# A change to a kernel

A Trainium2 kernel in Tile. Each change is traced through the code before it is run; then its result is given, and at the end why.

## The inputs

From the reference program:

~~~python
D_MODEL = 1024
BATCH = 1
SEQ = 1024
DEPTH = 2
CTX_LEN = 256
GRID_W = 64
D_MIX = D_MODEL
D_SSD = D_MIX // 2
SSD_HEAD_DIM = 64
SSD_HEADS = D_SSD // SSD_HEAD_DIM
SSD_GROUPS = 2
SSD_HPG = SSD_HEADS // SSD_GROUPS
SSD_STATE = 128
SSD_CONV = 3
SSD_CHUNK = 128
D_S5 = D_MIX - D_SSD
S5_CH = 16
S5_GROUPS = D_S5 // S5_CH
S5_STATE = 64
FFN_CONV = 3
D_FF = 2816
XBC_DIM = D_SSD + 2 * SSD_GROUPS * SSD_STATE
D_PROJ = D_SSD + XBC_DIM + 2 * SSD_HEADS + D_S5
NORM_EPS = 1e-6
kernel_name = 'hybrid_bidir_ssd_s5_flow_block'
~~~

The reference program's inputs, by name, type and shape:

~~~text
x: float32 [1, 1024, 1024]
c: float32 [1, 1024]
ctx: float32 [1, 256, 1024]
c_ctx: float32 [1024]
w_ada: float32 [2, 1024, 6144]
b_ada: float32 [2, 6144]
g_pre_mix: float32 [2, 1024]
g_post_mix: float32 [2, 1024]
g_pre_ffn: float32 [2, 1024]
g_post_ffn: float32 [2, 1024]
w_in: float32 [2, 1024, 2064]
ssd_conv_w: float32 [2, 3, 1024]
ssd_conv_b: float32 [2, 1024]
ssd_dt_bias: float32 [2, 2, 8]
ssd_a_log: float32 [2, 2, 8]
ssd_d: float32 [2, 8]
ssd_norm_g: float32 [2, 512]
s5_a_re: float32 [2, 2, 32, 64]
s5_a_im: float32 [2, 2, 32, 64]
s5_log_dt: float32 [2, 2, 32]
s5_b_re: float32 [2, 32, 64, 16]
s5_b_im: float32 [2, 32, 64, 16]
s5_c_re: float32 [2, 32, 16, 64]
s5_c_im: float32 [2, 32, 16, 64]
s5_d: float32 [2, 512]
s5_glu_w: float32 [2, 512, 512]
s5_glu_b: float32 [2, 512]
w_out: float32 [2, 1024, 1024]
ffn_w_up: float32 [2, 1024, 5632]
ffn_conv_w: float32 [2, 3, 5632]
ffn_conv_b: float32 [2, 5632]
ffn_w_down: float32 [2, 2816, 1024]
~~~

## The kernel

This version passes the check below. Parts that the changes do not touch are left out, as marked.

~~~python
import itertools
import math
from contextlib import ExitStack
import concourse.bass as bass
import concourse.tile as tile
from concourse import mybir
from concourse._compat import with_exitstack
F32 = mybir.dt.float32
F32R = mybir.dt.float32r
I32 = mybir.dt.int32
AF = mybir.ActivationFunctionType
OP = mybir.AluOpType
AX = mybir.AxisListType
P = 128
D = 1024
KT = D // P
SEQ = 1024
CTX = 256
TOK = SEQ + CTX
DEPTH = 2
NCH = TOK // P
NG = 32
GP = 16
# ... lines 24 to 27 left out
CA = TOK // 8 + GAP
# ... lines 29 to 34 left out
def dap(t, offset, dims):
    return bass.AP(tensor=t.tensor, offset=t.offset + offset, ap=[list(d) for d in dims])
class Queue:
    def __init__(self, kern, eng):
        self.kern, self.eng, self.last = kern, eng, None
    def __getattr__(self, name):
        f = getattr(self.eng, name)
        def call(*a, **k):
            i = f(*a, **k)
            if self.last is not None:
                self.kern.order(i, self.last)
            self.tail = i
            return i
        return call
class Ahead:
    def __init__(self, todo):
        self.todo, self.ready = list(todo), []
    def fetch(self):
        if self.todo:
            self.ready.append(self.todo.pop(0)())
    def __call__(self, fetch=True):
        if not self.ready:
            self.fetch()
        w = self.ready.pop(0)
# ... lines 59 to 100 stand in the diff
        self.dff = I["ffn_w_down"].shape[1]
        self.pe, self.sp = Queue(self, tc.nc.tensor), Queue(self, tc.nc.sync)
        self.bg, self.fg, self.late, self.flags, self.fgn, self.ytb = [], [], [], set(), 1, 2
        self.hold = None
        self.pause = False
    def pools(self):
        tc, ctx = self.tc, self.ctx
        self.const = ctx.enter_context(tc.tile_pool(name="const", bufs=1))
        self.par = ctx.enter_context(tc.tile_pool(name="par", bufs=2))
        self.tiny = ctx.enter_context(tc.tile_pool(name="tiny", bufs=1))
        self.wp = ctx.enter_context(tc.tile_pool(name="wp", bufs=2))
        self.act = ctx.enter_context(tc.tile_pool(name="act", bufs=1))
        self.units, self.unit_of = list(range(33)), {}
        self.psm = ctx.enter_context(tc.tile_pool(name="psm", bufs=4, space=bass.MemoryType.PSUM))
        self.pss = ctx.enter_context(tc.tile_pool(name="pss", bufs=4, space=bass.MemoryType.PSUM))
        self.dram = ctx.enter_context(tc.tile_pool(name="dram", bufs=1, space=bass.MemoryType.DRAM))
    def pool(self, name, bufs=1, **kw):
        return self.tc.tile_pool(name=name, bufs=bufs, reuse_waits="tile", **kw)
    def tick(self, n=1):
        for _ in range(n):
            late, self.late = self.late, []
            for k, f in late:
                if k:
                    self.late.append((k - 1, f))
                else:
                    f()
            for _ in range(self.fgn):
                while self.fg and next(self.fg[0], StopIteration) is StopIteration:
                    self.fg.pop(0)
            while self.bg and not self.pause:
                it = self.bg.pop(0)
                if next(it, StopIteration) is not StopIteration:
                    self.bg.append(it)
                    break
# ... lines 135 to 144 left out
    def flag(self, name, it):
        self.flags.add(name)
        def run():
            yield from it
            self.flags.discard(name)
        return run()
    def psum(self, name="ps"):
        return self.pss.tile([P, 512], F32, name=name, tag="ps")
# ... lines 153 to 169 left out
    def vexp(self, out, x, shape, pool=None):
# ... lines 171 to 186 left out
        s1, s2 = mk("ve_s1", I32), mk("ve_s2", I32)
# ... lines 188 to 190 left out
        v.tensor_scalar(s1, h, 127.0, 8388608.0, op0=OP.add, op1=OP.mult)
        v.tensor_scalar(s2, k, 127.0, 8388608.0, op0=OP.add, op1=OP.mult)
        v.scalar_tensor_tensor(q, q, 1.0, s1.bitcast(F32), op0=OP.add, op1=OP.mult)
        v.tensor_tensor(out, q, s2.bitcast(F32), op=OP.mult)
# ... lines 195 to 232 left out
    def s5_tables(self, l, pool, pa):
        nc, I = self.nc, self.I
        v = nc.vector
        lam = self.par.tile([P, 2, 3, 32], F32, name="lam", bufs=1)
        pw = pool.tile([P, 2, 9, 32], F32, name="pw")
# ... lines 238 to 240 left out
        if True:
            if True:
# ... lines 243 to 253 left out
                step = pa.tile([32, 2], F32, name="step")
# ... lines 255 to 298 left out
                fr = pa.tile([P, 2, 32], F32, name="fr")
# ... lines 300 to 320 left out
        T = dict(lam=lam, wt=self.dram.tile([P, GP, 2, 2, P], F32, name=f"wt{l}"),
                 ct=self.dram.tile([P, NG, 3 * P], F32, name=f"ct{l}"))
        self.T[l] = T
# ... lines 324 to 329 left out
    def s5_tabw(self, l, T, par, pool, engs, G=2, nb=2, lag=0):
        nc = self.nc
        pw, nC, bb, dcol = par
        def put(w, e, d):
            for i in range(0, G, 2):
                ps = self.psum()
                for g in range(2):
                    for j in range(2):
                        self.pe.transpose(ps[:, (2 * g + j) * P:(2 * g + j + 1) * P],
                                          w[j][:, i + g].rearrange("p k c -> p (k c)"), self.ident)
                ws = pool.tile([P, 2, 2 * P], F32, name="ws", bufs=3 if lag else 1)
                nc.scalar.copy(ws.rearrange("p g n -> p (g n)"), ps)
                g0 = G * e + i
                self.defer(1, lambda ws=ws, g0=g0: self.sp.dma_start(
                    T["wt"][:, g0:g0 + 2, d].rearrange("p g j n -> p g (j n)"), ws))
# ... lines 345 to 355 left out
    def s5_tabc(self, l, T, par, pool, engs, G=2, nb=2, lag=0):
        nc, v = self.nc, self.nc.vector
        pw, nC, bb, dcol = par
# ... lines 359 to 414 left out
        for _ in range(4 + 4 * lag):
# ... lines 416 to 419 left out
    def s5_inputs(self, T, X, ut, pool):
        nc = self.nc
        nxt = None
        for i in range(9):
            cur, nxt = nxt, []
            if i < 8:
# ... lines 426 to 428 left out
                for g in (2 * i, 2 * i + 1):
                    W = pool.tile([P, 2, 2, P], F32, name="tabW", bufs=3)
# ... lines 431 to 457 left out
        t = pool.tile([P, 2, 4, n], F32, name="sp")
# ... lines 459 to 492 left out
        tail = self.sp.tail
# ... lines 494 to 498 left out
    def s5_out(self, T, ut, xh, yd, pool, c0=0):
# ... lines 500 to 522 left out
            ps = self.psm.tile([P, 512], F32, name="mm")
# ... lines 524 to 538 left out
        nc, I, par = self.nc, self.I, self.par
        v = nc.vector
        pr = self.prs[l] = {}
        rows = par.tile([P, P], F32, name="rows", tag="rows", bufs=3)
        segs = [("b_ada", 48), ("g_pre_mix", 8), ("g_post_mix", 8), ("g_pre_ffn", 8), ("g_post_ffn", 8),
                ("ssd_conv_w", 24), ("ssd_conv_b", 8), ("s5_glu_b", 4), ("ssd_norm_g", 4)]
# ... lines 545 to 551 left out
        ps = self.psum()
# ... lines 553 to 557 left out
        nt = 2 * self.dff // P
        n = 2 * nt
        fc = par.tile([P, 4 * nt], F32, name="fcols")
        fr = [par.tile([P, P], F32, name="frows", tag="rows", bufs=3) for _ in range(2)]
# ... lines 562 to 587 left out
        ps = self.psum()
# ... lines 589 to 593 left out
    def ada(self, l, pr, blocks, n1, ahead, gap=0):
        nc, v = self.nc, self.nc.vector
        if "ada" not in pr:
            pr["ada"] = self.par.tile([P, 48, 2], F32, name="ada")
        w = self.I["w_ada"]
        nb = len(blocks)
        todo = [(i, k) for i in range(nb) for k in range(0, KT, n1)]
        raws, ps = {}, None
        for n in range(len(todo) + ahead):
            if n < len(todo):
                i, k = todo[n]
                if n1 == 1:
                    raw = self.unit(512).unsqueeze(1)
                else:
                    raw = self.wp.tile([P, n1, 512], F32, name="adaw", bufs=1)
# ... lines 609 to 611 left out
            if n >= ahead:
                i, k0 = todo[n - ahead]
                raw = raws.pop(n - ahead)
# ... lines 615 to 627 left out
        ps = self.psum()
# ... lines 629 to 632 left out
        v.tensor_tensor(b4(pr["ada"]), ps[:, :4 * m].rearrange("p (j i r) -> p i j r", j=4, r=2),
                        b4(pr["b_ada"].unsqueeze(2)).to_broadcast([P, nb, 4, 2]), op=OP.add)
    def modvec(self, pr, which, k0=0, k1=KT):
# ... lines 636 to 650 left out
    def split(self, src, nk, n=P, eng=None):
        nc = self.nc
        raw = self.wp.tile([P, KT * P], F32, name="raw")
        hi = self.wp.tile([P, KT * P], F32R, name="whi")
        lo = self.wp.tile([P, KT * P], F32R, name="wlo")
        m = nk * n
        self.sp.last = nc.sync.dma_start(raw[:, :m].rearrange("p (k n) -> p k n", n=n), src)
# ... lines 658 to 661 left out
    def mm3(self, ps, w, a, sl, first=True, last=True):
        mm = self.nc.tensor.matmul
        whi, wlo = w
        for k, (ahi, alo) in enumerate(a):
            mm(ps, whi[:, k], ahi[:, sl], start=first and k == 0, stop=False)
            mm(ps, whi[:, k], alo[:, sl], start=False, stop=False)
            i = mm(ps, wlo[:, k], ahi[:, sl], start=False, stop=last and k == len(a) - 1)
        self.pe.last = i
    def unit(self, n, dt=F32):
        i = self.units.pop(0)
        u = self.act.tile([P, UN], F32, name="unit", tag=f"unit{i}")[:, :n]
        self.unit_of[u.tensor.name] = i
        return u if dt is F32 else u.bitcast(dt)
    def free(self, *ts):
        for t in ts:
            u = self.unit_of.pop(t.tensor.name, None)
            if u is not None:
                self.units.append(u)
    def stats(self, xs, n, pool, bufs=3):
        nc, v = self.nc, self.nc.vector
        tmp = lambda name: pool.tile([P, n], F32, name=name, tag="nt", bufs=bufs)
        acc = tmp("sq")
# ... lines 684 to 688 left out
    def sqsum(self, acc, x, first, tmp):
        if first:
            self.nc.scalar.activation(acc, x, AF.Square)
        else:
            sq = tmp("sqk")
            self.nc.scalar.activation(sq, x, AF.Square)
            self.nc.vector.tensor_tensor(acc, acc, sq, op=OP.add)
    def rsums(self, acc, n, cnt):
        nt = n // P
        ps = self.psum()
# ... lines 699 to 703 left out
    def rms(self, acc, n, cnt):
        nt = n // P
# ... lines 706 to 714 left out
    def segs(self, t0, n):
        c = max(0, min(CTX - t0, n))
        return [(slice(a, b), r) for a, b, r in ((0, c, 1), (c, n, 0)) if a < b]
    def prenorm(self, xs, blk, R, A, B, out, pool, eng=None):
        for k in range(KT):
            out.append(self.split_act(self.normed(xs, k, blk, R, A, B, pool), blk[1], eng))
            yield
# ... lines 722 to 726 left out
    def affine(self, t, x, k, blk, R, A, B):
        t0, n, _ = blk
        self.nc.vector.tensor_tensor(t, x, R, op=OP.mult)
        for sl, r in self.segs(t0, n):
            self.nc.scalar.activation(t[:, sl], t[:, sl], AF.Identity, bias=B[:, k, r:r + 1], scale=A[:, k, r:r + 1])
    def halves(self, src, n, out, pool):
        h = n // 2
        v, g = self.nc.vector, self.nc.gpsimd
        lo, hi = slice(0, h), slice(h, n)
        out += [[] for _ in range(7)]
        for k in range(KT // 2):
            b1, b2 = src(k), src(k + 4)
            t12, t34 = self.unit(n), self.unit(n)
            t1, t2, t3, t4 = t12[:, lo], t12[:, hi], t34[:, lo], t34[:, hi]
            v.tensor_tensor(t1, b1[:, hi], b1[:, lo], op=OP.subtract)
            v.tensor_tensor(t3, b2[:, hi], b1[:, hi], op=OP.subtract)
            v.tensor_tensor(t2, b2[:, hi], t1, op=OP.subtract)
            v.tensor_tensor(t4, b2[:, lo], t2, op=OP.subtract)
            u = self.unit(n, F32R)
            self.nc.scalar.copy(u[:, lo], b1[:, lo])
            g.tensor_tensor(u[:, hi], b1[:, lo], u[:, lo].bitcast(F32), op=OP.subtract)
            out[0].append((u[:, lo], u[:, hi]))
            for t, eng, i, j in ((b2, v, 5, 6), (t12, g, 4, 1), (t34, v, 2, 3)):
                x, y = self.split_act(t, n, eng)
                out[i].append((x[:, lo], y[:, lo]))
                out[j].append((x[:, hi], y[:, hi]))
# ... lines 753 to 760 stand in the diff
        f = lambda t: t[:, :x.shape[1] * P].rearrange("p (k n) -> p k n", n=P)
        hi, lo = f(w[0]), f(w[1])
# ... lines 763 to 805 stand in the diff
        yield
        add(ra[:, hi], mul(1), ra[:, lo])
        yield
        add(rb[:, hi], mul(2), ra[:, hi])
        yield
        add(rb[:, lo], mul(3), rb[:, hi])
        yield
        ps = mul(4)
        add(rb[:, hi], ps, rb[:, hi])
        add(ra[:, hi], ps, ra[:, hi])
        yield
        add(ra[:, lo], mul(5), ra[:, lo])
        yield
        add(ra[:, hi], mul(6), ra[:, hi])
        yield
    def split_act(self, t, n, eng=None, new=None):
        hi, lo = new or (self.unit(n, F32R), self.unit(n, F32R))
        self.nc.scalar.copy(hi, t)
        (eng or self.nc.vector).tensor_tensor(lo, t, hi.bitcast(F32), op=OP.subtract)
        return hi, lo
    def residual(self, blk, new):
        t0, n, _ = blk
# ... lines 828 to 832 left out
    def postnorm(self, xs, blk, G, pool, save, res=None, each=None):
        nc, v = self.nc, self.nc.vector
        t0, n, _ = blk
        R = yield from self.stats(xs, n, pool, self.nb)
        for k in range(KT):
            if res:
                xk = res[k]
            else:
                xk = pool.tile([P, n], F32, name="xk", tag="nt")
# ... lines 842 to 851 left out
    def load_block(self, blk, pool, copy):
        t0, n, _ = blk
        xt = pool.tile([P, KT, HB], F32, name="xt", tag="big", bufs=2)
        T = []
        for j in range(n // P):
            tok = t0 + j * P
            for h in range(2):
                t = self.unit(512)
                src = dap(self.I["ctx"], tok * D + 512 * h, [[D, P], [1, 512]]) if tok < CTX else \
# ... lines 861 to 875 left out
        t0, n, _ = blk
# ... lines 877 to 882 left out
            ps = self.psm.tile([P, 512], F32, name="mm")[:, :n]
# ... lines 884 to 886 left out
    def proj_first(self, ws, a):
        o = [[(t0, n, self.psm.tile([P, 512], F32, name="mm")[:, :n]) for t0, n in BLK0[0][2]] for _ in ws]
# ... lines 889 to 893 left out
        def it(pieces):
# ... lines 895 to 898 left out
    def proj_u(self, w, H, m, blocks, ut, pool):
# ... lines 900 to 907 left out
        def put():
            for g in range(8):
                self.sp.dma_start(dap(ut, (8 * m + g) * CA, [[NG * CA, CH], [CH * NG * CA, T8], [1, CA]]),
                                  ub[g * CH:(g + 1) * CH])
        self.defer(0, put)
    def split_dt(self, l):
        nc, g = self.nc, self.nc.gpsimd
        raw = self.wp.tile([P, KT, 16], F32, name="rawdt", tag="raw")
        self.sp.last = nc.sync.dma_start(raw, self.win(l, 1536, 16))
# ... lines 917 to 926 left out
        for _, t0, n, ps in self.proj(w, H, parts):
            h = t0 // HB
            self.nc.scalar.copy(dtT[64 * h:64 * h + 64, t0 - h * HB:t0 - h * HB + n], ps[:64])
    def proj_z(self, l, H, m, w, parts, xbc, pool, tanh=False):
        nc = self.nc
        for _, t0, n, ps in self.proj(w, H, parts):
# ... lines 933 to 962 left out
    def proj_conv(self, W, H, i, parts, xbc, pr, halo, pool, pp, src=None):
# ... lines 964 to 990 left out
    def ssd_pre(self, dtT, pr, cumr, keep, pool, S):
        nc, v = self.nc, self.nc.vector
        W = NCH * 16
# ... lines 994 to 1021 left out
        self.after = v.scalar_tensor_tensor(v3(dA), v3(dt), -1.0, pr["ea"][:, None, :].to_broadcast([P, NCH, 16]),
                               op0=OP.mult, op1=OP.mult)
        yield
        ps = self.psum()
# ... lines 1026 to 1033 left out
        ps = self.psum()
# ... lines 1035 to 1045 left out
        ps = self.psum()
# ... lines 1047 to 1062 left out
        ps = self.psum()
# ... lines 1064 to 1114 left out
    def ssd_loads(self, c, dr, xbc, out, pool):
# ... lines 1116 to 1119 left out
        if out:
            C["R"] = []
            for d in range(2):
                R = pool.tile([P, 8, P], F32, name="R", bufs=5)
# ... lines 1124 to 1129 left out
    def ssd_first(self, C, hf, S, xbc, dr, pool):
# ... lines 1131 to 1146 left out
        for d, hp in ((0, C["hf"]), (1, C["hb"])):
            R = C["R"][d]
# ... lines 1149 to 1165 left out
    def ssd_second(self, C, pr, yp, pool):
# ... lines 1167 to 1174 left out
        Y = pool.tile([P, 4, P], F32, name="Y", tag="yt", bufs=self.ytb)
        nc.gpsimd.tensor_tensor(Y, C["xf"], pr["dcol"].unsqueeze(2).to_broadcast([P, 4, P]), op=OP.mult)
        v.tensor_tensor(Y, v4(yd), Y, op=OP.add)
# ... lines 1178 to 1185 left out
    def ssd_norm(self, yp, tok, xbc, Y, blks, pr, pool):
# ... lines 1187 to 1191 left out
        R = yield from self.stats([yp[:, k] for k in range(4)], 2 * P, pool, 2)
        for b, (t0, n, _) in enumerate(blks):
# ... lines 1194 to 1196 left out
            sl = slice(a - tok, e - tok)
# ... lines 1198 to 1211 left out
    def s5_gate(self, W, G, GS, segs, pieces, Y, pr):
# ... lines 1213 to 1217 left out
                ps = self.psm.tile([P, 512], F32, name="mm")[:, :n]
# ... lines 1219 to 1227 left out
        self.free(*itertools.chain(*GS))
    def wout(self, W, blk, y, new, mt, place=None, done=None):
        nc = self.nc
        a = []
        for k in range(KT):
            a.append(self.split_act(y[k], blk[1], new=place and place(k)))
            self.free(y[k])
        for m in range(KT):
            w = W()
            out = new()
            mt.append(out)
            for o, n in blk[2]:
                ps = self.psm.tile([P, 512], F32, name="mm")[:, :n]
                self.mm3(ps, w, a, slice(o, o + n))
                nc.scalar.copy(out[:, o:o + n], ps)
            if done:
# ... lines 1244 to 1261 stand in the diff
                ft = s * nt + j
                w = self.split(dap(self.I["ffn_w_up"], l * D * F + ft * P, [[F, P], [P * F, KT], [1, P]]), KT, eng=nc.gpsimd if s or l else None)
                c = pool.tile([P, n], F32, name="fc", bufs=self.fcb)
                for o, m in pieces:
                    row = CTX if t0 + o < CTX else 64
                    ps = self.psm.tile([P, 512], F32, name="mm")[:, :m]
                    self.mm3(ps, w, h2, slice(o, o + m))
                    cp = c[:, o:o + m]
                    nc.scalar.activation(cp, ps, AF.Identity, bias=f[3][:, ft:ft + 1], scale=f[1][:, ft:ft + 1])
# ... lines 1271 to 1274 left out
                    v.scalar_tensor_tensor(cr[:, :, :row - 1], pv[:, :, 1:], f[2][:, ft:ft + 1], cr[:, :, :row - 1],
                                           op0=OP.mult, op1=OP.add)
                half.append(c)
                self.tick()
            nc.scalar.activation(half[0], half[0], AF.Silu)
            v.tensor_tensor(half[0], half[0], half[1], op=OP.mult)
            g = pool.tile([P, 2, n], F32R, name="g", bufs=gsz + 1)
            nc.scalar.copy(g[:, 0], half[0])
            v.tensor_tensor(g[:, 1], half[0], g[:, 0].bitcast(F32), op=OP.subtract)
# ... lines 1284 to 1295 stand in the diff
                if gi == 0:
                    acc.append(new())
                self.tick()
                for o, c in pieces:
                    ps = self.psm.tile([P, 512], F32, name="mm")[:, :c]
                    self.mm3(ps, w, [G[j] for j in grp], slice(o, o + c))
                    if gi == 0:
# ... lines 1303 to 1318 stand in the diff
            for s in range(2):
                ft = s * nt + j
                c = pool.tile([P, n], F32, name="fc", bufs=2)
                nc.scalar.activation(c, r[s], AF.Identity, bias=f[3][:, ft:ft + 1], scale=f[1][:, ft:ft + 1])
                half.append(c)
            yield
            for s in range(2):
                ft = s * nt + j
# ... lines 1327 to 1332 left out
                    nc.scalar.activation(half[0], half[0], AF.Silu)
                yield
            v.tensor_tensor(half[0], half[0], half[1], op=OP.mult)
            yield
            g = pool.tile([P, 2, n], F32R, name="g", bufs=gsz + 1)
            nc.scalar.copy(g[:, 0], half[0])
            yield
            v.tensor_tensor(g[:, 1], half[0], g[:, 0].bitcast(F32), op=OP.subtract)
# ... lines 1341 to 1350 stand in the diff
            for _ in post:
# ... lines 1352 to 1359 stand in the diff
            if gi + 1 == ng:
                self.free(*itertools.chain(*itertools.chain(*B)))
                for _ in post:
                    pass
            for m in range(KT):
                if gi + 1 == ng:
                    next(tail, None)
                if m % 2 == 0:
                    raw = self.wp.tile([P, KT * P], F32, name="raw")[:, :len(grp) * 2 * P]
                    raw = raw.rearrange("p (k n) -> p k n", n=2 * P)
                    self.sp.last = nc.sync.dma_start(raw, dap(self.I["ffn_w_down"], (l * self.dff + grp[0] * P) * D + m * P,
                                                              [[D, P], [P * D, len(grp)], [1, 2 * P]]))
                    w = self.wp.tile([P, 2, 4 * P], F32R, name="wd", tag="whi")
                    w = w[:, 0], w[:, 1]
                else:
                    w = self.unit(4 * P, F32R), self.unit(4 * P, F32R)
                wu = w
                w = self.split_to(w, raw[:, :, m % 2 * P:m % 2 * P + P], v if m < 3 or gi + 1 == ng and m % 2 else nc.gpsimd)
                next(post, None)
# ... lines 1379 to 1392 stand in the diff
        return acc
    def mods(self, l, cbs, which, par=False, gap=0):
        if par:
            yield from self.params(l, self.sp)
        yield from self.ada(l, self.prs[l], cbs, 2, 1, gap)
        for w in which:
            self.modvec(self.prs[l], w)
    def chain(self, l, blk, mt, out, pool, res=None):
        pr = self.prs[l]
        A, B = pr["A2"], pr["ada"][:, 24:32]
        tmp = lambda name: pool.tile([P, blk[1]], F32, name=name, tag="nt", bufs=self.nb)
        R = None
        def each(k):
            nonlocal R
            R = R or tmp("sq")
            self.sqsum(R, mt[k], k == 0, tmp)
        if l == DEPTH - 1:
            yield from self.postnorm(mt, blk, pr["G1"], pool, True, res, each)
            yield from self.rms(R, blk[1], D)
        else:
            yield from self.postnorm(mt, blk, pr["G1"], pool, True, res)
            R = yield from self.stats(mt, blk[1], pool, self.nb)
        if l == DEPTH - 1:
# ... lines 1416 to 1434 stand in the diff
        yield from self.rms(R[1], n, D)
        for k in range(KT):
# ... lines 1437 to 1443 stand in the diff
        t0, n, _ = blk
        v = self.nc.vector
        tmp = lambda name: pool.tile([P, 4, P], F32, name=name, tag="nt")
        yield from self.rms(R, n, D)
        for j in range(n // P):
            t = slice(j * P, (j + 1) * P)
            for h in range(2):
                ks = slice(4 * h, 4 * h + 4)
                x, xk = tmp("xs"), tmp("xk")
                self.sp.dma_start(x, md[:, ks, t])
                self.sp.dma_start(xk, self.xd[:, ks, t0 + j * P:t0 + (j + 1) * P])
                yield
                v.tensor_tensor(x, x, R[:, None, t].to_broadcast([P, 4, P]), op=OP.mult)
                for k in range(4):
                    v.scalar_tensor_tensor(x[:, k], x[:, k], G[:, 4 * h + k, 0:1], xk[:, k], op0=OP.mult, op1=OP.add)
# ... lines 1459 to 1466 left out
    def last_out(self, blk, R, G, pool):
        t0, n, _ = blk
        nc, v = self.nc, self.nc.vector
        res, rows, ps, xs = [], {}, {}, []
# ... lines 1471 to 1476 left out
        def tail():
# ... lines 1478 to 1492 left out
        def done(m, x):
            self.sqsum(R, x, m == 0, lambda name: pool.tile([P, n], F32, name=name, tag="nt"))
            nc.scalar.activation(x, x, AF.Copy, scale=G[:, m, 0:1])
            xs.append(x)
            if m == 6:
                keep(0, self.psum)
        def finish():
            keep(1, lambda: self.psm.tile([P, 512], F32, name="mm"))
            yield
            rs = self.rsums(R, n, D)
            for h in range(2):
                for j in range(n // P):
                    ob = rows[j, h]
                    v.scalar_tensor_tensor(ob, ps[j, h], rs[:, j:j + 1], ob, op0=OP.mult, op1=OP.add)
                    self.sp.dma_start(dap(self.out, (t0 - CTX + j * P) * D + h * 512, [[D, P], [1, 512]]), ob)
# ... lines 1508 to 1521 stand in the diff
    def layer(self, l, H):
        nc, dr = self.nc, self.dram
        pr = self.prs[l]
        last = l == DEPTH - 1
        g = nc.gpsimd
        blks = BLK1 if last else BLK0
        yd = dr.tile([512, T8, CA], F32, name=f"yd{l}")
        xh = dr.tile([GP, 2, P, 2, CA], F32, name=f"xh{l}")
# ... lines 1530 to 1534 left out
        pz = [(0, CTX, HB - CTX)] + p1 if last else p0 + p1
        halo = self.par.tile([P, 8, 2], F32, name="halo")
        lefts, es = ExitStack(), ExitStack()
# ... lines 1538 to 1540 left out
        W = Ahead([tile_(4 + i) for i in range(0 if l else 3, 4)] +
# ... lines 1542 to 1546 left out
        with self.inp0 if l == 0 else ExitStack() as es0:
# ... lines 1548 to 1557 left out
            T = self.T[l]
# ... lines 1559 to 1583 left out
        X = px.tile([P, 2, 32, CA + 1], F32, name="X")
        with self.pool(f"inb{l}", side="right") as pool:
            conv = lambda i, p, pp=None: self.proj_conv(W, H, i, p, xbc, pr, halo, pool, pp)
            with self.pool(f"si{l}") as pu:
                it = self.s5_inputs(T, X, ut, pu)
# ... lines 1589 to 1606 left out
            post = lefts.enter_context(self.pool(f"sp{l}"))
# ... lines 1608 to 1639 left out
        Y, mt = [[None] * KT for _ in range(2)], []
# ... lines 1641 to 1645 left out
        def work():
# ... lines 1647 to 1652 left out
            segs = [blks[0][2], [(0, blks[1][1])]]
# ... lines 1654 to 1656 left out
            G, GS = [[], []], [[], []]
# ... lines 1658 to 1690 left out
        bg = work()
        def fill(it, n):
            for _ in range(n):
                next(it, None)
# ... lines 1695 to 1698 left out
        for t in range(NCH + 2):
# ... lines 1700 to 1716 left out
            if t == 8:
                bg = itertools.chain(bg, self.wout(W, blks[0], Y[0], lambda: self.unit(blks[0][1]), mt))
            n = (4,4,5,5,5,5,5,3,2,2,2,2)[t]
            fill(bg, n // 2)
            for i in old:
                next(i, None)
            fill(bg, n - n // 2)
            if t > 6:
                self.tick(1)
        for i in norms:
            fill(i, 5)
        fill(bg, 100)
        rights.close()
        while self.bg:
            self.tick()
        self.nb = 3
        pn = es.enter_context(self.pool(f"n{l}", self.nb))
# ... lines 1734 to 1767 stand in the diff
            fill(ch, 3)
            if last and i < 5:
                LW.step()
# ... lines 1771 to 1812 stand in the diff
        fs.close()
        return H
    def run(self):
        nc, tc = self.nc, self.tc
        self.pools()
        self.consts()
        self.xd = self.dram.tile([P, KT, TOK], F32, name="xd")
        self.prs = [None] * 2
        self.T = [None] * 2
        H = [[], []]
        v, g = nc.vector, nc.gpsimd
        self.keep0 = self.open_keep(0)
        self.tabs = ExitStack()
        pt = self.tabs.enter_context(self.pool("tp0", side="right"))
        def run(it):
# ... lines 1828 to 1834 left out
        with self.pool("r0", side="right") as pool, self.pool("nr0", 3, side="right") as p2, self.pool("s5a0") as pa:
# ... lines 1836 to 1841 left out
            ada = [self.ada(0, pr[0], range(h, 4, 2), 1, 16) for h in range(2)]
            ws = []
# ... lines 1844 to 1862 left out
            R = run(st)
            run(ada[0])
            self.modvec(pr[0], "A1", 0, 4)
            pn = self.prenorm(xt, BLK0[0], R, pr[0]["A1"], pr[0]["ada"], H[0], p2, g)
# ... lines 1867 to 1885 left out
            R = run(st)
            tp = run(tb)
# ... lines 1888 to 1891 left out
        self.tab = ExitStack()
# ... lines 1893 to 1898 left out
        self.fg = [self.flag("tabs", tabs())]
        self.bg = [self.mods(0, range(4, 12), ("G1", "A2", "G2"), False, 1)]
        for l in range(DEPTH):
            H = self.layer(l, H)
# ... lines 1903 to 1911 left out
def kernel(**inputs):
# ... lines 1913 to 1924 left out
    for i, (shape, dtype) in enumerate(_OUTS):
        dt = _mybir.dt.from_np(_np.dtype(dtype))
        outs.append(nc.dram_tensor(f"out_{i}_dram", shape, dt, kind="ExternalOutput").ap())
# ... lines 1928 to 1931 left out
~~~

## The check

Each version is built for the chip and then run in the instruction-level simulator with its race detector on. The run must end, and the outputs must be finite and agree with the reference within bounds. A version can fail by a data race, a semaphore race, a deadlock, NaN or inf, wrong values, a read of memory that it has not written, or a refusal by the build. The simulator fills memory that was never written with NaN and refuses most reads of bytes that still belong to an earlier tile. Tile gives a tile its slot at its first write; tiles of one tag take their slots in the order in which the code first writes them, while other ready work may be reordered; a deadlock over slots is found when the kernel is built.

## Change 1, to the kernel above

~~~diff
--- before.py
+++ after.py
@@ -59,42 +59,16 @@
         if fetch:
             self.fetch()
         return w
-class Steps:
-    def __init__(self, todo):
-        self.todo, self.out, self.gen = list(todo), None, None
-    def begin(self):
-        self.out, self.gen = [], iter(())
-        if self.todo:
-            self.gen = self.todo.pop(0)(self.out)
-            next(self.gen)
+class Stream:
+    def __init__(self, gen, out):
+        self.gen, self.out = gen, out
     def step(self):
         next(self.gen, None)
+    def fill(self, n):
+        while len(self.out) < n:
+            self.step()
     def take(self):
-        if self.out is None:
-            self.begin()
-        for _ in self.gen:
-            pass
-        out = self.out
-        self.begin()
-        return out
-class Steps:
-    def __init__(self, todo):
-        self.todo, self.out, self.gen = list(todo), None, None
-    def begin(self):
-        self.out, self.gen = [], iter(())
-        if self.todo:
-            self.gen = self.todo.pop(0)(self.out)
-            next(self.gen)
-    def step(self):
-        next(self.gen, None)
-    def take(self):
-        if self.out is None:
-            self.begin()
-        for _ in self.gen:
-            pass
-        out = self.out
-        self.begin()
-        return out
+        return self.out.pop(0)
 class Kern:
     def __init__(self, ctx, tc, I, out):
         self.ctx, self.tc, self.nc, self.I, self.out = ctx, tc, tc.nc, I, out
@@ -753,8 +727,8 @@
             self.free(t12, t34)
             yield
     def slot(self, pool):
-        i, self.ring = self.ring, (self.ring + 1) % 7
-        w = pool.tile([P, 2, 4 * P], F32R, name="ws", bufs=5) if i < 5 else \
+        i, self.ring = self.ring, (self.ring + 1) % (self.nsw + 2)
+        w = pool.tile([P, 2, 4 * P], F32R, name="ws", bufs=self.nsw) if i < self.nsw else \
             self.wp.tile([P, 2, 4 * P], F32R, name="ws", tag="wlo")
         return w[:, 0], w[:, 1]
     def split_to(self, w, x, eng):
@@ -763,43 +737,52 @@
         self.nc.scalar.copy(hi, x)
         eng.tensor_tensor(lo, x, hi.bitcast(F32), op=OP.subtract)
         return hi, lo
-    def left(self, src, out, pool):
+    def lefts(self, srcs, out, pool):
         nc, v, g = self.nc, self.nc.vector, self.nc.gpsimd
         m = 4 * P
-        raw = {}
-        for i in (2, 3, 0, 1):
-            raw[i] = pool.tile([P, m], F32, name="rw", bufs=6)
-            self.sp.last = nc.sync.dma_start(raw[i].rearrange("p (k n) -> p k n", n=P),
-                                             src(i // 2)[:, i % 2 * 4:i % 2 * 4 + 4])
-        a11, a12, a21, a22 = [raw[i] for i in range(4)]
-        s1, s2 = self.unit(m), self.unit(m)
-        put = lambda x, eng: out.append(self.split_to(self.slot(pool), x.rearrange("p (k n) -> p k n", n=P), eng))
+        todo = [(p, i) for p in srcs for i in (2, 3, 0, 1)]
+        put = lambda x, eng: out.append(self.split_to(self.slot(pool()), x.rearrange("p (k n) -> p k n", n=P), eng))
+        def load():
+            if todo:
+                p, i = todo.pop(0)
+                x = pool().tile([P, m], F32, name="rw", bufs=self.nrw)
+                self.sp.last = nc.sync.dma_start(x.rearrange("p (k n) -> p k n", n=P), p[i // 2][:, i % 2 * 4:i % 2 * 4 + 4])
+                return x
+        a = [load() for _ in range(4)]
         yield
-        g.tensor_tensor(s1, a21, a22, op=OP.add)
-        put(a11, v)
-        yield
-        g.tensor_tensor(s2, s1, a11, op=OP.subtract)
-        put(s2, v)
-        yield
-        g.tensor_tensor(a21, a11, a21, op=OP.subtract)
-        put(a21, v)
-        yield
-        put(a22, g)
-        yield
-        put(s1, v)
-        self.free(s1)
-        yield
-        g.tensor_tensor(s2, a12, s2, op=OP.subtract)
-        put(a12, g)
-        yield
-        put(s2, g)
-        self.free(s2)
-    def seven(self, w, b, n, ra, rb):
+        while a[0] is not None:
+            a21, a22, a11, a12 = a
+            s1, s2 = self.unit(m), self.unit(m)
+            g.tensor_tensor(s1, a21, a22, op=OP.add)
+            put(a11, v)
+            yield
+            g.tensor_tensor(s2, s1, a11, op=OP.subtract)
+            put(s2, v)
+            yield
+            g.tensor_tensor(a21, a11, a21, op=OP.subtract)
+            put(a21, v)
+            a = [load()]
+            yield
+            put(a22, g)
+            a += [load(), load()]
+            yield
+            put(s1, v)
+            self.free(s1)
+            yield
+            g.tensor_tensor(s2, a12, s2, op=OP.subtract)
+            put(a12, g)
+            a.append(load())
+            yield
+            put(s2, g)
+            self.free(s2)
+            yield
+    def seven(self, W, b, n, ra, rb):
         v = self.nc.vector
         lo, hi = slice(0, n // 2), slice(n // 2, n)
         def mul(i):
             ps = self.psm.tile([P, 512], F32, name="mm")[:, :n // 2]
-            self.mm3(ps, w[i], b[i], slice(0, n // 2))
+            self.mm3(ps, W.take(), b[i], slice(0, n // 2))
+            W.step()
             return ps
         add = lambda o, ps, x: v.tensor_tensor(o, ps, x, op=OP.add)
         self.nc.scalar.copy(ra[:, lo], mul(0))
@@ -1244,18 +1227,15 @@
                 done(m, out)
             yield
         self.free(*itertools.chain(*a))
-    def ffn(self, l, blk, h2, new, pr, pool, ng):
+    def ffn(self, l, blk, h2, new, pr, pool, ng, before, tail, done, W):
         nc, v = self.nc, self.nc.vector
         t0, n, pieces = blk
         nt = self.dff // P
         F = 2 * self.dff
         f = pr["ffn"]
-        gsz = -(-nt // ng)
-        groups, j = [], 0
-        for i in range(ng):
-            e = j + (nt - j) // (ng - i)
-            groups.append(list(range(j, e)))
-            j = e
+        cuts = [nt * i // ng for i in range(ng + 1)]
+        groups = [list(range(*c)) for c in zip(cuts, cuts[1:])]
+        gsz = max(len(x) for x in groups)
         def up_tile(j):
             half = []
             for s in range(2):
@@ -1284,12 +1264,13 @@
             return g[:, 0], g[:, 1]
         G, acc = {}, []
         for gi, grp in enumerate(groups):
-            for j in grp:
+            if gi + 1 == ng:
+                before()
+            for j in grp + (groups[gi + 1][:1] if gi + 1 < ng else []):
                 if j not in G:
                     G[j] = up_tile(j)
-            if gi + 1 < ng:
-                j = groups[gi + 1][0]
-                G[j] = up_tile(j)
+            if gi + 1 == ng:
+                self.free(*itertools.chain(*h2))
             for m in range(KT):
                 w = self.split(dap(self.I["ffn_w_down"], (l * self.dff + grp[0] * P) * D + m * P,
                                    [[D, P], [P * D, len(grp)], [1, P]]), len(grp), eng=nc.gpsimd)
@@ -1303,16 +1284,21 @@
                         nc.scalar.copy(acc[m][:, o:o + c], ps)
                     else:
                         v.tensor_tensor(acc[m][:, o:o + c], ps, acc[m][:, o:o + c], op=OP.add)
-        self.free(*itertools.chain(*h2))
-        return acc
-    def ffn_halves(self, l, blk, B, W, new, pr, pool, ng, tail, done=None):
+                if gi + 1 == ng:
+                    done(m, acc[m])
+                    next(tail, None)
+                    if m >= KT - 3:
+                        W.step()
+        for _ in tail:
+            pass
+    def ffn_halves(self, l, blk, B, W, new, pr, pool, pw, ng, before, tail, done):
         nc, v = self.nc, self.nc.vector
-        t0, n, _ = blk
+        t0, n, pieces = blk
         nt = self.dff // P
         f = pr["ffn"]
-        gsz = -(-nt // ng)
         cuts = [nt * i // ng for i in range(ng + 1)]
         groups = [list(range(*c)) for c in zip(cuts, cuts[1:])]
+        gsz = max(len(x) for x in groups)
         post = iter(())
         def gate(j, r, out):
             half = []
@@ -1341,10 +1327,9 @@
             out += [g[:, 0], g[:, 1]]
         def up(j):
             nonlocal post
-            w = W.take()
-            r = [pool.tile([P, n], F32, name=f"fr{s}", bufs=2) for s in range(2)]
-            for i, _ in enumerate(self.seven(w, B, n, *r)):
-                W.step()
+            W.fill(self.nsw + 2)
+            r = [pw.tile([P, n], F32, name=f"fr{s}", bufs=self.nfr) for s in range(2)]
+            for i, _ in enumerate(self.seven(W, B, n, *r)):
                 next(post, None)
                 if i in (2, 5):
                     self.tick()
@@ -1352,8 +1337,13 @@
                 pass
             G[j] = []
             post = gate(j, r, G[j])
+            if self.nfr == 1:
+                for _ in range(3):
+                    next(post)
         G, acc = {}, []
         for gi, grp in enumerate(groups):
+            if gi + 1 == ng:
+                before()
             for j in grp + groups[gi + 1][:1] if gi + 1 < ng else grp:
                 if j not in G:
                     up(j)
@@ -1379,14 +1369,15 @@
                 if gi == 0:
                     acc.append(new())
                 self.tick()
-                ps = self.psm.tile([P, 512], F32, name="mm")[:, :n]
-                self.mm3(ps, w, [G[j] for j in grp], slice(0, n))
+                for o, c in pieces:
+                    ps = self.psm.tile([P, 512], F32, name="mm")[:, :c]
+                    self.mm3(ps, w, [G[j] for j in grp], slice(o, o + c))
+                    if gi == 0:
+                        nc.scalar.copy(acc[m][:, o:o + c], ps)
+                    else:
+                        v.tensor_tensor(acc[m][:, o:o + c], ps, acc[m][:, o:o + c], op=OP.add)
                 self.free(*wu)
-                if gi == 0:
-                    nc.scalar.copy(acc[m], ps)
-                else:
-                    v.tensor_tensor(acc[m], ps, acc[m], op=OP.add)
-                if gi + 1 == ng and done:
+                if gi + 1 == ng:
                     done(m, acc[m])
         for _ in tail:
             pass
@@ -1416,19 +1407,19 @@
             yield from self.halves(lambda k: self.normed(mt, k, blk, R, A, B, pool), blk[1], out, pool)
         else:
             yield from self.prenorm(mt, blk, R, A, B, out, pool)
-    def stream(self, l, blk, md, R, hd, pool):
-        pr = self.prs[l]
+    def stream(self, blk, md, R, G, A, B, hd, pool):
         t0, n, _ = blk
         v = self.nc.vector
         tmp = lambda name: pool.tile([P, n], F32, name=name, tag="nt")
         yield from self.rms(R[0], n, D)
         for k in range(KT):
             x, xk = tmp("xs"), tmp("xk")
-            self.sp.dma_start(x, md[k])
+            self.sp.dma_start(x, md[:, k])
             self.sp.dma_start(xk, self.xd[:, k, t0:t0 + n])
             yield
             v.tensor_tensor(x, x, R[0], op=OP.mult)
-            v.scalar_tensor_tensor(x, x, pr["G1"][:, k, 0:1], xk, op0=OP.mult, op1=OP.add)
+            for sl, r in self.segs(t0, n):
+                v.scalar_tensor_tensor(x[:, sl], x[:, sl], G[:, k, r:r + 1], xk[:, sl], op0=OP.mult, op1=OP.add)
             self.sp.dma_start(self.xd[:, k, t0:t0 + n], x)
             yield
             self.sqsum(R[1], x, k == 0, tmp)
@@ -1437,7 +1428,7 @@
             x = tmp("xs")
             self.sp.dma_start(x, self.xd[:, k, t0:t0 + n])
             yield
-            self.affine(x, x, k, blk, R[1], pr["A2"], pr["ada"][:, 24:32])
+            self.affine(x, x, k, blk, R[1], A, B)
             self.sp.dma_start(hd[k], x)
             yield
     def stream_out(self, blk, md, R, G, pool):
@@ -1508,14 +1499,14 @@
             yield
         return tail(), done, finish()
     def s5_setup(self, l, side, engs):
-        pt = self.stack.enter_context(self.pool(f"tp{l}", side=side))
-        with self.pool(f"s5a{l}", side=side) as pa:
-            tp = yield from self.s5_tables(l, pt, pa)
-        with self.pool(f"tab{l}", side=side) as pb:
-            yield from self.s5_tabw(l, self.T[l], tp, pb, engs)
-            for _ in range(4):
-                yield
-            yield from self.s5_tabc(l, self.T[l], tp, pb, engs)
+        with self.pool(f"tp{l}", side=side) as pt:
+            with self.pool(f"s5a{l}", side=side) as pa:
+                tp = yield from self.s5_tables(l, pt, pa)
+            with self.pool(f"tab{l}", side=side) as pb:
+                yield from self.s5_tabw(l, self.T[l], tp, pb, engs)
+                for _ in range(4):
+                    yield
+                yield from self.s5_tabc(l, self.T[l], tp, pb, engs)
     def open_keep(self, l):
         es = ExitStack()
         return es, es.enter_context(self.pool(f"keep{l}", side="right"))
@@ -1734,34 +1725,38 @@
         pm = es.enter_context(self.pool(f"m{l}", 8))
         new = lambda: pm.tile([P, blks[0][1]], F32, name="acc")
         mt1, H2 = [], [[], []]
-        fs, place, done = ExitStack(), None, None
+        n1 = blks[1][1]
+        fs, place = ExitStack(), None
+        pg = fs.enter_context(self.pool(f"f{l}", 2)) if last else None
+        pw = pg
+        nt, F = self.dff // P, 2 * self.dff
+        self.ring, self.nsw, self.nrw, self.nfr = (0, 5, 6, 2) if last else (0, 3, 4, 1)
+        md = [self.dram.tile([P, KT, n1], F32, name=f"md{l}{b}") for b in range(2)]
+        hd = [[self.dram.tile([P, n1], F32, name=f"h{l}{b}{k}") for k in range(KT)] for b in range(2)]
         if last:
-            pg = fs.enter_context(self.pool(f"f{l}", 2))
-            self.ring = 0
-            nt, F = self.dff // P, 2 * self.dff
-            up = lambda j: lambda out: self.left(lambda s: dap(self.I["ffn_w_up"], l * D * F + (s * nt + j) * P,
-                                                               [[F, P], [P * F, KT], [1, P]]), out, pg)
-            md = [self.dram.tile([P, KT, blks[1][1]], F32, name=f"md{b}") for b in range(2)]
-            hd = [self.dram.tile([P, blks[1][1]], F32, name=f"h{k}") for k in range(KT)]
             R = self.wp.tile([P, 2, 512], F32, name="R", tag="adaw", bufs=1)
-            def away(d):
-                def done(m, x):
-                    self.sqsum(R[:, 0], x, m == 0, lambda name: pn.tile([P, 512], F32, name=name, tag="nt"))
-                    self.sp.dma_start(d[:, m], x)
-                return done
-            done = away(md[0])
-            LW = Steps([up(j) for j in range(nt)] * 2)
-            LW.begin()
+            R = R[:, 0], R[:, 1]
+        else:
+            R = [pn.tile([P, n1], F32, name=f"R{i}", bufs=1) for i in range(2)]
+        up = lambda j: [dap(self.I["ffn_w_up"], l * D * F + (s * nt + j) * P, [[F, P], [P * F, KT], [1, P]]) for s in range(2)]
+        ops = []
+        LW = Stream(self.lefts([up(j) for j in range(nt)] * (2 if last else 1), ops, lambda: pw), ops)
+        def away(d):
+            def done(m, x):
+                self.sqsum(R[0], x, m == 0, lambda name: pn.tile([P, n1], F32, name=name, tag="nt"))
+                self.sp.dma_start(d[:, m], x)
+            return done
+        if last:
+            LW.step()
             def place(k):
-                n = blks[1][1]
                 if k < 4:
-                    g = pg.tile([P, 2, n], F32R, name="g", bufs=4)
-                    return g[:, 0], g[:, 1]
+                    x = pg.tile([P, 2, n1], F32R, name="g", bufs=4)
+                    return x[:, 0], x[:, 1]
                 if k < 6:
-                    return [pg.tile([P, n], F32R, name="fa", tag=f"fr{s}", bufs=2) for s in range(2)]
-                return [pg.tile([P, n], F32R, name="fa", tag=t, bufs=b) for t, b in ((("fc", 2),) * 2, (("rw", 6),) * 2)[k - 6]]
+                    return [pg.tile([P, n1], F32R, name="fa", tag=f"fr{s}", bufs=2) for s in range(2)]
+                return [pg.tile([P, n1], F32R, name="fa", tag=t, bufs=b) for t, b in ((("fc", 2),) * 2, (("rw", 6),) * 2)[k - 6]]
         res = self.residual(blks[0], lambda: self.unit(blks[0][1]))
-        it = self.wout(W, blks[1], Y[1], new, mt1, place, done)
+        it = self.wout(W, blks[1], Y[1], new, mt1, place, away(md[0]))
         ch = self.chain(l, blks[0], mt, H2[0], pn, res)
         for i in range(7):
             fill(it, 1)
@@ -1771,42 +1766,47 @@
         for i in (it, ch):
             fill(i, 100)
         self.before = es
-        self.stack = fs
         if not last:
             pg = fs.enter_context(self.pool(f"f{l}", 2))
+            self.bg += [self.flag("A1", self.mods(1, range(4), ("A1",), True)),
+                        self.flag("s5", self.s5_setup(1, "right", itertools.repeat(g)))]
         self.fgn = 1 if last else 2
-        self.fg = [self.stream(l, blks[1], [md[0][:, k] for k in range(KT)], (R[:, 0], R[:, 1]), hd, pn) if last else
-                   self.chain(l, blks[1], mt1, H2[1], pn)]
-        if not last:
-            self.bg += [self.flag("A1", self.mods(1, range(4), ("A1",), True)),
-                        self.s5_setup(1, "right", itertools.repeat(g))]
-        self.fcb = 3
-        def load(k):
-            t = pn.tile([P, blks[1][1]], F32, name="hk", tag="nt")
-            self.sp.dma_start(t, hd[k])
-            return t
+        self.fg = [self.stream(blks[1], md[0], R, pr["G1"], pr["A2"], pr["ada"][:, 24:32], hd[0], pn)]
+        self.fcb = 2
         H = [[], []]
-        def finish(b, acc):
-            blk = blks[b]
+        def load(b):
+            def f(k):
+                t = pn.tile([P, n1], F32, name="hk", tag="nt")
+                self.sp.dma_start(t, hd[b][k])
+                return t
+            return f
+        def before():
+            nonlocal pw
+            while self.fg or "s5" in self.flags or "A1" in self.flags:
+                self.tick()
+            if pw is None:
+                pw = fs.enter_context(self.pool(f"g{l}"))
+                LW.step()
+        def first_next():
+            for k in range(KT):
+                H[0].append(self.split_act(load(1)(k), n1, g if k % 2 else nc.vector))
+                yield
+        def finish(acc, blk):
             yield from self.postnorm(acc, blk, pr["G2"], pn, True)
             R = yield from self.stats(acc, blk[1], pn)
-            yield from self.prenorm(acc, blk, R, self.prs[1]["A1"], self.prs[1]["ada"], H[b], pn)
-        for b, blk in enumerate(blks):
-            if last:
-                lt, done, fin = (self.halves(load, blk[1], H2[1], pn), away(md[1]), None) if b == 0 else \
-                    self.last_out(blk, R[:, 0], pr["G2"], pn)
-                acc = self.ffn_halves(l, blk, H2[b], LW, new, pr, pg, 8, lt, done)
-            else:
-                acc = self.ffn(l, blk, H2[b], new, pr, pg, 5)
-            if not last:
-                while "A1" in self.flags:
-                    self.tick()
-                if b == 0:
-                    self.bg.append(self.mods(1, range(4, 12), ("G1", "A2", "G2")))
-            if last:
-                self.fg.append(fin or self.stream_out(blk, md[1], R[:, 0], pr["G2"], pn))
-            else:
-                self.fg.append(finish(b, acc))
+            yield from self.prenorm(acc, blk, R, self.prs[1]["A1"], self.prs[1]["ada"], H[1], pn)
+        tail = self.halves(load(0), n1, H2[1], pn)
+        if last:
+            self.ffn_halves(l, blks[0], H2[0], LW, new, pr, pg, pw, 8, before, tail, away(md[1]))
+            self.fg.append(self.stream_out(blks[0], md[1], R[0], pr["G2"], pn))
+            tail, done, fin = self.last_out(blks[1], R[0], pr["G2"], pn)
+        else:
+            self.ffn(l, blks[0], H2[0], new, pr, pg, 8, before, tail, away(md[1]), LW)
+            self.bg.append(self.mods(1, range(4, 12), ("G1", "A2", "G2")))
+            self.fg.append(self.stream(blks[0], md[1], R, pr["G2"], self.prs[1]["A1"], self.prs[1]["ada"], hd[1], pn))
+            tail, done = first_next(), lambda m, x: None
+        acc = self.ffn_halves(l, blks[1], H2[1], LW, new, pr, pg, pw, 8, before, tail, done)
+        self.fg.append(fin if last else finish(acc, blks[1]))
         while self.bg or last and self.fg:
             self.tick()
         self.flush()
~~~

### Trace

1. The hunks in order.
 - `Steps` (defined twice) becomes `Stream`, a queue `out` fed by one generator.
 - `slot` rings over `self.nsw + 2` slots: tag `ws` in the pool, the rest tag `wlo` in `wp`.
 - `left` becomes `lefts`, one generator over all tiles, with `rw` at `nrw` buffers and two units `s1`, `s2`.
 - `seven` takes one operand per product and steps once after it.
 - `ffn` gains `before`, `tail`, `done`, `W`, frees `h2` earlier, and changes its groups.
 - `ffn_halves` gains `pw`, `before`, pieces in the down product, and `nfr` buffers for `fr0`/`fr1`.
 - `stream` takes G, A, B and handles segments.
 - `s5_setup` scopes pool `tp` itself.
 - `layer` gives layer 0 DRAM tiles `md`, `hd`, sums `R`, and a new pool `g0`; its second block goes through `ffn_halves`.

2. `Stream` and `lefts`. The first step only loads. After that, each trip of `while a[0] is not None` has seven puts and seven yields, so one step makes one operand. Put order is a11, s2, a21, a22, s1, a12, s2, the same as the old list `w[0..6]`. `todo` order (2,3,0,1) matches `a21, a22, a11, a12 = a`. Could a load be missing? One load after put 3, two after put 4, one after put 6: four, in the order a21, a22, a11, a12.

3. Can `fill` spin for ever, since `next(self.gen, None)` ends silently? Layer 0: 22 tiles give 154 operands. At the last `up`, 147 are taken and 7 remain; `fill(5)` is satisfied. Last layer: `fill(7)` over 44 tiles; at the last tile exactly 7 remain. It ends.

4. Slot ring, layer 0, `nsw` = 3. Ring places 0, 1, 2 are `ws` (3 buffers) and 3, 4 are `wlo` (2 buffers). `fill(5)` makes five live. `mul` takes the oldest, emits `mm3`, then steps, so the new put reuses a slot whose matmuls are already in the code. Five stay live until the generator ends. The last layer does the same with 7.

5. `wlo` is also used by `split` inside `ffn`. Would pending operands there starve it? `before` does one step (loads only), and `if m >= KT - 3` gives three steps at m = 5, 6, 7: puts at ring places 0, 1, 2, all in `ws`. The first `wlo` put comes in `fill`, after the last `split` of `ffn`. The down weights of `ffn_halves` use `raw`, `whi` and units. Closed.

6. `rw`, layer 0, `nrw` = 4. The fifth tile needs a slot after put 3. a21 has by then been read by s1, rewritten and split, with nothing later. Loads 6 and 7 need a22 (put 4 emitted) and a11 (last read in `a11 - a21`). The eighth follows put 6 of a12. Each slot has its release emitted first. In the last layer, six slots hold four loads plus the two `fa` of `place(7)`. The next load can take the slot of a21, and the `fa` are done once `wout` ends.

7. `fr0`/`fr1` with one buffer. The next `seven` writes `ra` while `post` may still read it: a slot cycle? After `gate` is created, `for _ in range(3): next(post)` runs. The first stop follows both activations on `r[s]`; the second and third are the `yield` at the end of each trip of the second loop, where the neighbouring taps are added. Lines 1327 to 1332 are left out, but after these stops the printed remainder touches only `half` and `g`. All reads of `r` are thus emitted before the next tile's first write.

8. Group sizes: cuts are 0,2,5,8,11,13,16,19,22, so `gsz` = 3 and `g` has 4 buffers: three live plus the lookahead. `fc` at 2 covers `half[0]`, `half[1]`; both paths name 2 buffers. Down weights span 3·256 = 768 of 1024 columns in `raw`, and 384 of 512 in `wd`.

9. Widths. `md`, `hd`, `R` are `n1` wide, yet block 0 of layer 0 also goes through `away(md[1])` with `acc` of `blks[0][1]` columns. Does n differ? BLK0 is left out. The old code fed `acc` of width `blks[0][1]` to `stats(acc, blk[1], pn)` for both blocks, which needs equal widths. The halves are n//2 in a 512-column PSUM tile, and the down product now goes by `pieces`, so each output stays in a bank as the Trainium skill's PSUM page asks. Closed as far as printed lines reach.

10. Units, 33 in all. `halves` keeps 7 per k and 28 at the end, with a peak of 21 + 9 = 30. In `ffn` the 16 of `h2` are freed before the `m` loop. The tail's four k finish at m = 3; `s1`, `s2` come at m = 5. During `ffn_halves`: at most 28 + 2 + 2 for `wu` = 32. The old layer 0 held H2[0] and H2[1], 32 units, so at most one other is out. Last layer, m = 3: B is freed and the next tile's seven puts are complete, so `s1`, `s2` are free; peak 30. The 16 of `first_next` come after B is freed. It fits.

11. Who writes `hd` and `R` before their reads? `done` of `wout` sums into `R[0]` from m = 0 and writes `md[0]`. `stream` turns it into `R[0]`, saves `xd`, writes `hd[0]`. `before` runs ticks until `self.fg` is empty, so `hd[0]` is complete before `halves` loads it, and `R[0]` is finished with before `away(md[1])` restarts it. The second `stream` writes `hd[1]`; the second `before` drains it ahead of `first_next`. `prs[1]["A1"]` exists, since the first `before` waits for flag `A1`.

12. `stream` on block 0: `segs(0, n)` gives columns 0–255 with r = 1 and the rest with r = 0, for G2 and in `affine`. `xd` of block 0 was saved by `postnorm(..., True, ...)`. This equals the replaced postnorm and prenorm. In the last layer c = 0, one segment, unchanged.

13. Tag `nt`, three buffers: `done` of layer 0's `wout` adds `sqk` between steps of `chain`. The last layer already interleaves this with two long-held sums in `chain`; layer 0 holds one at a time. An `sqk` waiting for a slot waits on a short-lived tile whose remaining uses need no later tile. `halves` holds two `hk` per step and `done` one `sqk`. No cycle.

14. Pools. `tp1`, `s5a1`, `tab1` now close on the right inside the generator. The printed part of `T` holds `lam` from `par` and DRAM tiles only. Deferred stores read `tab` tiles, and `tab` already closed at that point before. `before` waits for flag `s5` before entering `g0`, which sits above `f0` on the left and closes with `fs` in order. Space: `g0` adds 12 KiB of `ws`, 8 of `rw`, two `fr`; `f0` loses two `g` and one `fc`; the right pools are gone. The total cannot be formed from the printed lines.

15. Names and engines. `nonlocal pw` and `lambda: pw` see the new pool; `ffn_halves` is called after it is set. `first_next` uses GpSimd on SBUF only, as the Trainium skill's PSUM page requires. `hd[1]` of the last layer is never written or read. No printed line uses the dropped `self.stack`.

16. No certain fault was found. The riskiest access is the rewrite of the single-buffered `fr` tiles, closed by the three `next(post)`; after it comes the unsummed space of `g0`, eased by the wait for flag `s5`. The forecast is that the version passes, with a refusal for space as the chief residual.

Verdict before the run: it passes the check (chance of passing: 78 in 100).

### Result

The version passed the check.

## Why change 1 passed

A near version deadlocked:

~~~text
DeadlockException: Deadlock detected!
Tile unit_14490 (needed by I-14492, InstTensorCopy from kernel.py::763) is waiting for a slot of tag 'unit6' of pool 'act' (bufs=1); all of that tag's slots are held by unit_14117.
Tile ws_14243 (needed by I-14244, InstTensorCopy from kernel.py::763) is waiting for a slot of tag 'ws' (without tag= or offset=, a tile's tag is its name) of pool 'g0' (bufs=3); all of that tag's slots are held by ws_14135, ws_14154, ws_14225.
[cut]
~~~

From that version to this one (the hunks that bear on the fault; 3 others are left out):

~~~diff
--- before.py
+++ after.py
@@ -60,40 +60,14 @@
             self.fetch()
         return w
-class Steps:
-    def __init__(self, todo):
-        self.todo, self.out, self.gen = list(todo), None, None
-    def begin(self):
-        self.out, self.gen = [], iter(())
-        if self.todo:
-            self.gen = self.todo.pop(0)(self.out)
-            next(self.gen)
+class Stream:
+    def __init__(self, gen, out):
+        self.gen, self.out = gen, out
     def step(self):
         next(self.gen, None)
+    def fill(self, n):
+        while len(self.out) < n:
+            self.step()
     def take(self):
-        if self.out is None:
-            self.begin()
-        for _ in self.gen:
-            pass
-        out = self.out
-        self.begin()
-        return out
-class Steps:
-    def __init__(self, todo):
-        self.todo, self.out, self.gen = list(todo), None, None
-    def begin(self):
-        self.out, self.gen = [], iter(())
-        if self.todo:
-            self.gen = self.todo.pop(0)(self.out)
-            next(self.gen)
-    def step(self):
-        next(self.gen, None)
-    def take(self):
-        if self.out is None:
-            self.begin()
-        for _ in self.gen:
-            pass
-        out = self.out
-        self.begin()
-        return out
+        return self.out.pop(0)
 class Kern:
     def __init__(self, ctx, tc, I, out):
@@ -764,41 +738,50 @@
         eng.tensor_tensor(lo, x, hi.bitcast(F32), op=OP.subtract)
         return hi, lo
-    def left(self, src, out, pool):
+    def lefts(self, srcs, out, pool):
         nc, v, g = self.nc, self.nc.vector, self.nc.gpsimd
         m = 4 * P
-        raw = {}
-        for i in (2, 3, 0, 1):
-            raw[i] = pool.tile([P, m], F32, name="rw", bufs=self.nrw)
-            self.sp.last = nc.sync.dma_start(raw[i].rearrange("p (k n) -> p k n", n=P),
-                                             src(i // 2)[:, i % 2 * 4:i % 2 * 4 + 4])
-        a11, a12, a21, a22 = [raw[i] for i in range(4)]
-        s1, s2 = self.unit(m), self.unit(m)
-        put = lambda x, eng: out.append(self.split_to(self.slot(pool), x.rearrange("p (k n) -> p k n", n=P), eng))
+        todo = [(p, i) for p in srcs for i in (2, 3, 0, 1)]
+        put = lambda x, eng: out.append(self.split_to(self.slot(pool()), x.rearrange("p (k n) -> p k n", n=P), eng))
+        def load():
+            if todo:
+                p, i = todo.pop(0)
+                x = pool().tile([P, m], F32, name="rw", bufs=self.nrw)
+                self.sp.last = nc.sync.dma_start(x.rearrange("p (k n) -> p k n", n=P), p[i // 2][:, i % 2 * 4:i % 2 * 4 + 4])
+                return x
+        a = [load() for _ in range(4)]
         yield
-        g.tensor_tensor(s1, a21, a22, op=OP.add)
-        put(a11, v)
-        yield
-        g.tensor_tensor(s2, s1, a11, op=OP.subtract)
-        put(s2, v)
-        yield
-        g.tensor_tensor(a21, a11, a21, op=OP.subtract)
-        put(a21, v)
-        yield
-        put(a22, g)
-        yield
-        put(s1, v)
-        self.free(s1)
-        yield
-        g.tensor_tensor(s2, a12, s2, op=OP.subtract)
-        put(a12, g)
-        yield
-        put(s2, g)
-        self.free(s2)
-    def seven(self, w, b, n, ra, rb):
+        while a[0] is not None:
+            a21, a22, a11, a12 = a
+            s1, s2 = self.unit(m), self.unit(m)
+            g.tensor_tensor(s1, a21, a22, op=OP.add)
+            put(a11, v)
+            yield
+            g.tensor_tensor(s2, s1, a11, op=OP.subtract)
+            put(s2, v)
+            yield
+            g.tensor_tensor(a21, a11, a21, op=OP.subtract)
+            put(a21, v)
+            a = [load()]
+            yield
+            put(a22, g)
+            a += [load(), load()]
+            yield
+            put(s1, v)
+            self.free(s1)
+            yield
+            g.tensor_tensor(s2, a12, s2, op=OP.subtract)
+            put(a12, g)
+            a.append(load())
+            yield
+            put(s2, g)
+            self.free(s2)
+            yield
+    def seven(self, W, b, n, ra, rb):
         v = self.nc.vector
         lo, hi = slice(0, n // 2), slice(n // 2, n)
         def mul(i):
             ps = self.psm.tile([P, 512], F32, name="mm")[:, :n // 2]
-            self.mm3(ps, w[i], b[i], slice(0, n // 2))
+            self.mm3(ps, W.take(), b[i], slice(0, n // 2))
+            W.step()
             return ps
         add = lambda o, ps, x: v.tensor_tensor(o, ps, x, op=OP.add)
@@ -1345,8 +1328,7 @@
         def up(j):
             nonlocal post
-            w = W.take()
+            W.fill(self.nsw + 2)
             r = [pw.tile([P, n], F32, name=f"fr{s}", bufs=self.nfr) for s in range(2)]
-            for i, _ in enumerate(self.seven(w, B, n, *r)):
-                W.step()
+            for i, _ in enumerate(self.seven(W, B, n, *r)):
                 next(post, None)
                 if i in (2, 5):
~~~

The place most likely to break was the operand ring at `nsw` = 3. `slot` then hands out three `ws` buffers of pool `g0` and two of tag `wlo`, five in all, while one tile needs seven operands.

The near version's `left` was stepped during the previous tile's products and run to its end by `take`, so all seven operands of a tile were in `out` before `seven` issued that tile's first product. The sixth put comes round to the slot of the tile's first put, whose matmuls come later in the code. The message shows it: `ws_14243` waits while `ws_14135`, `ws_14154` and `ws_14225` hold all three buffers of `ws`. That order alone is no deadlock if those matmuls can be scheduled ahead of the put; the other line suggests why they could not. A `unit` tile written by the copy in `split_to` is a down weight (`wu`), and the older unit that holds `unit6` fits `s1` or `s2` of the unfinished `left`. At the end of a group the down products stand before the next tile's products and share the PSUM tag `mm` with them, so the two waits likely close one cycle; the message is cut and does not show all of it.

In the passing version `self.mm3(ps, W.take(), b[i], slice(0, n // 2))` is followed by `W.step()`. Each product is issued before the put that reuses its slot, and `W.fill(self.nsw + 2)` never asks for more operands than the ring has slots. The deciding rule is Tile's slot rule, as the check and the message give it: when all of a tag's slots are held, a first write waits until an earlier tile of the tag is released.

At `nsw` = 5 the ring has seven slots, which is why seven operands at once were safe in the earlier passing kernel.

On a chip. No chip run of this version is shown, and a pass in the simulator leaves that open.

The trace in hindsight. The forecast was right. Step 4 decided it: five live operands, each refill after the `mm3` that frees its slot; step 6 gives the matching argument for `rw`.

Step 3's last-layer count holds: 44·7 = 308 operands, 301 taken before the last tile, 7 left. Its layer 0 count, 154 and 147, also holds. Step 8's cuts and maximum of 3 hold.

Step 9 rested on BLK0, step 7 partly on the omitted tap lines, and step 14 formed no space total. The pass settles, for the build and simulator, that the widths agree, the pools fit and no slot cycle remains over `nt`, `fr0`/`fr1` or the units.

To carry over. When a ring of tile slots is made smaller than the batch a producer emits, check that each consuming instruction is issued before the put that reuses its slot, and that any prefill asks for no more than the ring holds.
